# A change to a kernel

A Trainium2 kernel in Tile. Each change is traced through the code before it is run; then its result is given, and at the end why.

## The inputs

From the reference program:

~~~python
D_MODEL = 2048
BATCH = 1
SEQ = 256
DEPTH = 1
DEC_BATCH = 8
DEC_SEQ = 1
PAST_LEN = 2048
PAGE_SIZE = 128
HEAD_DIM = 64
ATT_WIDTH = D_MODEL // 2
N_Q_HEADS = ATT_WIDTH // HEAD_DIM
N_KV_HEADS = 4
GQA_GROUP = N_Q_HEADS // N_KV_HEADS
KV_WIDTH = N_KV_HEADS * HEAD_DIM
RWKV_WIDTH = D_MODEL - ATT_WIDTH
RWKV_HEADS = RWKV_WIDTH // HEAD_DIM
WINDOW = 128
BLOCK = 128
N_BUCKETS = 32
MAX_DISTANCE = 128
DECAY_LORA = 64
AAA_LORA = 64
GATE_LORA = 128
D_FF = 5504
ATT_COLS = ATT_WIDTH + 2 * KV_WIDTH
SHIFT_COLS = 3 * RWKV_WIDTH + DECAY_LORA + AAA_LORA + GATE_LORA
IN_COLS = ATT_COLS + SHIFT_COLS
RMS_EPS = 1e-5
GN_EPS = 64e-5
FFN_RES = 0.5
kernel_name = "hymba_swa_sink_rwkv7_macaron_step"
~~~

The reference program's inputs, by name, type and shape:

~~~text
x_prompt: float32 [1, 256, 2048]
x_sample: float32 [8, 1, 2048]
cache_k: float32 [1, 8, 128, 4, 64]
cache_v: float32 [1, 8, 128, 4, 64]
state_wkv: float32 [1, 8, 16, 64, 64]
state_shift: float32 [1, 8, 3328]
rel_bias: float32 [32, 16]
ffn1_norm: float32 [1, 2048]
ffn1_w_gate: float32 [1, 2048, 5504]
ffn1_w_up: float32 [1, 2048, 5504]
ffn1_w_down: float32 [1, 5504, 2048]
mix_norm: float32 [1, 2048]
w_in: float32 [1, 2048, 4864]
attn_sinks: float32 [1, 16]
shift_mu: float32 [1, 3328]
decay_w0: float32 [1, 1024]
decay_w2: float32 [1, 64, 1024]
aaa_a0: float32 [1, 1024]
aaa_a2: float32 [1, 64, 1024]
gate_g2: float32 [1, 128, 1024]
key_k: float32 [1, 1024]
key_a: float32 [1, 1024]
bonus_r_k: float32 [1, 16, 64]
ln_x_w: float32 [1, 1024]
ln_x_b: float32 [1, 1024]
w_out: float32 [1, 2048, 2048]
ffn2_norm: float32 [1, 2048]
ffn2_w_gate: float32 [1, 2048, 5504]
ffn2_w_up: float32 [1, 2048, 5504]
ffn2_w_down: float32 [1, 5504, 2048]
final_norm: float32 [2048]
~~~

## The kernel

This version passes the check below.

~~~python
import math
from contextlib import ExitStack, nullcontext
import numpy as np
import concourse.bass as bass
import concourse.tile as tile
from concourse import mybir
F32 = mybir.dt.float32
F32R = mybir.dt.float32r
AF = mybir.ActivationFunctionType
ALU = mybir.AluOpType
AX = mybir.AxisListType
P = 128
NP = 256
NB = 8
T = NP + NB
D = 2048
KD = 16
FF = 5504
NF = 43
NPAIR = 8
NSH = 26
NIN = 38
HALF = (slice(0, 64), slice(64, 128))
PARTS = [8, 7, 7, 7, 7, 7]
BATCH = [2, 2, 2, 2]
CH, NRAW, NHL = 4, 7, 7
NACC, NM = 3, 5
NS, NO, NY, NH, NT, NLD = 38, 8, 8, 40, 18, 6
NWARM = 7
NGM, NKR, NUV, NTT, NBT = 10, 5, 3, 2, 5
NSTEP = 2
DWAIT, RWAIT = (10, 9, 8, 8), (12, 11, 9, 10)
PW = (2, 1, 3, 2, 2)
ALPHA = math.exp(-0.5)
LKV = 26
SEQ = [('b', 0), ('b', 1), ('b', 2), ('b', 3), ('kv', 0), ('kv', 1), ('kv', 2), ('kv', 3), ('q', 0), ('q', 1), ('q', 2), ('q', 3), ('q', 4), ('q', 5), ('q', 6), ('q', 7)]
NSO = (12, 13)
PASS = [[0,1,2,3],[8,9,10,11,4,5],[6,7,12,13,14,15]]
VG1, VGM, VG2, VGF = 0, 16, 32, 48
VMU, VKK, VKA, VA0, VRK, VLW, VLB, VSK, VSD = 64, 90, 98, 106, 114, 122, 130, 138, 154
NVEC = 156
CID, CBO, CCM, CTR, CMK = 0, 128, 256, 384, 512
def body(tc, I, O):
    nc = tc.nc
    V, A, G, TE, SP = nc.vector, nc.scalar, nc.gpsimd, nc.tensor, nc.sync
    cnt = [0]
    def uid(s):
        cnt[0] += 1
        return f"{s}{cnt[0]}"
    def tt(e, out, a, b, op):
        return e.tensor_tensor(out=out, in0=a, in1=b, op=op)
    def stt(out, a, s, b, op0, op1):
        return V.scalar_tensor_tensor(out=out, in0=a, scalar=s, in1=b, op0=op0, op1=op1)
    def ts(e, out, a, s1, op0, s2=None, op1=None):
        k = {} if op1 is None else dict(op1=op1)
        e.tensor_scalar(out=out, in0=a, scalar1=s1, scalar2=s2, op0=op0, **k)
    def act(out, in_, f, **k):
        return A.activation(out=out, in_=in_, func=f, **k)
    def bc(ap, shape):
        return ap.broadcast_to(list(shape))
    def mm(out, lhsT, rhs, start=True, stop=True, **k):
        TE.matmul(out, lhsT, rhs, start=start, stop=stop, **k)
    def pairs(x):
        return x.rearrange("p (b a) -> p a b", a=2)
    def halves(x):
        return x.rearrange("p (a b) -> p a b", a=2)
    def woven(x):
        return x.rearrange("p (a b) -> p b a", a=2)
    tasks = []
    def tick(hold=()):
        for g in list(tasks):
            if g not in hold and next(g, tasks) is tasks:
                tasks.remove(g)
    def drain(only, hold=()):
        while any(g in only for g in tasks):
            tick(hold)
    def spawn(g):
        tasks.append(g)
        return g
    def pause(n):
        for _ in range(n):
            yield
    with ExitStack() as ctx:
        cp = ctx.enter_context(tc.tile_pool(name="cp", bufs=1))
        sp = ctx.enter_context(tc.tile_pool(name="sp", bufs=1))
        wp = ctx.enter_context(tc.tile_pool(name="wp", bufs=1))
        pp = ctx.enter_context(tc.tile_pool(name="pp", bufs=1, space=bass.MemoryType.PSUM))
        dp = ctx.enter_context(tc.tile_pool(name="dp", bufs=1, space=bass.MemoryType.DRAM))
        cur = [None]
        def slot(shape=(P, T), dt=F32, tag="s"):
            return sp.tile(list(shape), dt, tag=tag, bufs={"s": NS, "o": NO, "y": NY}[tag], name=uid(tag))
        def tmp(shape=(P, T), dt=F32):
            pool, n = cur[0]
            return pool.tile(list(shape), dt, tag="t", bufs=n, name=uid("t"))
        def acc():
            return pp.tile([P, 512], F32, tag="acc", bufs=NACC, name=uid("acc"))
        def mp():
            return pp.tile([P, 512], F32, tag="m", bufs=NM, name=uid("m"))
        def chunk(src, n, ahead=True):
            w = n * P
            with tc.high_priority() if ahead else nullcontext():
                raw = pre.pop(0) if pre else None
                ready = raw is not None
                if not ready:
                    raw = wp.tile([P, CH * P], F32, tag="raw", bufs=NRAW, name=uid("raw"))
                hi = wp.tile([P, CH * P], F32R, tag="hi", bufs=NHL, name=uid("hi"))
                lo = wp.tile([P, CH * P], F32R, tag="lo", bufs=NHL, name=uid("lo"))
                if not ready:
                    SP.dma_start(raw[:, :w], src)
                A.copy(hi[:, :w], raw[:, :w])
                cut = tt(V, lo[:, :w], raw[:, :w], hi[:, :w].bitcast(F32), ALU.subtract)
                cuts[:] = [cut.ins]
            return hi, lo
        pre, cuts, taken = [], [], []
        def gemm(ps, src, xs, step=None, rng=None, ahead=True):
            n = len(xs)
            for k0, k1 in [rng] if rng else [(k, min(n, k + CH)) for k in range(0, n, CH)]:
                hi, lo = chunk(src[:, k0 * P:k1 * P], k1 - k0, ahead)
                for k in range(k0, k1):
                    xh, xl = (woven(x) for x in xs[k])
                    o = ps[:, :T].rearrange("p (b a) -> p b a", a=2)
                    c = slice((k - k0) * P, (k - k0 + 1) * P)
                    mm(o, hi[:, c], xh, k == 0, False)
                    mm(o, hi[:, c], xl, False, False)
                    mm(o, lo[:, c], xh, False, k == n - 1)
                if step:
                    step()
        vec = cp.tile([P, NVEC], F32, name="vec")
        C = cp.tile([P, 640], F32, name="C")
        ss = cp.tile([P, NSH, NB], F32, name="ss")
        ones = cp.tile([P, P], F32, name="ones")
        G.memset(ones, 1.0)
        eps = cp.tile([P, 2], F32, name="eps")
        G.memset(eps[:, 0:1], 1e-5)
        G.memset(eps[:, 1:2], 64e-5)
        act(eps[:, 0:1], eps[:, 0:1], AF.Copy)
        warm = mp()
        for _ in range(NWARM):
            mm(warm[:, :P], ones, ones)
        def vc(i):
            return vec[:, i:i + 1]
        class Norm:
            def __init__(self, col, most=2, gain=None):
                self.col, self.most, self.xs, self.sums = col, most, [], [[], []]
                self.gain = gain
            def split(self, x, pin=False, tag="s", e=None):
                k = len(self.xs)
                g = vc(self.col + k) if self.gain is None else self.gain[:, k:k + 1]
                hi, lo = slot(dt=F32R, tag=tag), slot(dt=F32R, tag=tag)
                keep = tc.keep_in_program_order if pin else lambda i: i
                x = pairs(x)
                if e is None:
                    keep(act(halves(hi), x, AF.Copy, scale=g))
                else:
                    ts(e, halves(hi), x, g, ALU.mult)
                keep(stt(halves(lo), x, g, halves(hi).bitcast(F32), ALU.mult, ALU.subtract))
                self.xs.append((hi, lo))
            def square(self, x, e=0, pin=False):
                sq = slot(tag="o")
                keep = tc.keep_in_program_order if pin else lambda i: i
                if e:
                    keep(tt(V, sq, x, x, ALU.mult))
                else:
                    keep(act(sq, x, AF.Square))
                self.sums[e].append(sq)
                if len(self.sums[e]) == self.most:
                    a, b, *c = self.sums[e]
                    keep(tt((G, V)[e], b, b, a, ALU.add))
                    self.sums[e] = [b, *c]
            def rstd(self, r):
                ps = mp()
                p = self.sums[0] + self.sums[1]
                for i, q in enumerate(p):
                    mm(ps[:, :T], ones, q, i == 0, i == len(p) - 1)
                act(r, ps[:, :T], AF.Sqrt, scale=1.0 / D, bias=eps[:, 0:1])
                V.reciprocal(r, r)
                return r
        def early(pi):
            keep = tc.keep_in_program_order
            if pi == 1:
                keep(A.dma_start(vec, I["vec"]))
                keep(A.dma_start(C, I["cst"]))
                keep(A.dma_start(ss, I["shs"]))
        copies = [(n, c, b) for n, c in (("ks", "ck"), ("vs", "cv")) for b in range(NB)]
        def copy_one():
            n, c, b = copies.pop()
            tc.keep_in_program_order(A.dma_start(O[n][b, 0:127, :], I[c][b, 1:128, :]))
        def ffn(nrm, xr, gu, dn, nxt, load, begin=None, side=None):
            rstd = None
            f0 = 0
            for pi, nf in enumerate(PARTS):
                hs = [None] * nf
                late = []
                if begin:
                    early(pi)
                first = pi == 0
                if first:
                    banks = [acc() for _ in range(NACC)] + [mp() for _ in range(NM)]
                    n0 = len(banks) // 2
                    cutk = [0, 2, 4, 8, 12, KD, KD] if begin else [0, 4, 8, 12, KD, KD]
                    for k in range(cutk[1]):
                        load(k)
                    for k0, k1, k2 in zip(cutk, cutk[1:], cutk[2:]):
                        for i, ps in enumerate(banks):
                            xs = nrm.xs + [None] * (KD - len(nrm.xs))
                            gemm(ps, gu[i // 2, i % 2], xs, rng=(k0, k1), ahead=False)
                            k = k2 + i - len(banks)
                            if k >= k1:
                                load(k)
                            if begin:
                                begin(k0, i)
                    for f in range(n0):
                        raw = [tmp(), tmp()]
                        V.tensor_copy(raw[0], banks[2 * f][:, :T])
                        A.copy(raw[1], banks[2 * f + 1][:, :T])
                        late.append((f, *raw))
                for f in range(f0 + n0 if first else f0, f0 + nf):
                    pgu = [acc(), acc()]
                    if first and f == n0:
                        sq = iter(range(KD))
                        def step():
                            for k in [x for _, x in zip(range(2), sq)]:
                                nrm.square(xr[k], k % 2, True)
                    else:
                        step = None
                    if begin and pi and copies:
                        copy_one()
                    if side and pi:
                        next(side, None)
                    for ps, w in zip(pgu, (gu[f, 0], gu[f, 1])):
                        gemm(ps, w, nrm.xs, step)
                    last = f == f0 + nf - 1
                    if rstd is None:
                        rstd = nrm.rstd(tmp())
                    late.append((f, *(x[:, :T] for x in pgu)))
                    now = [late.pop()]
                    for _ in range(len(late) if last else min(len(late), 2 if first and f == n0 + 1 else 1)):
                        now.append(late.pop(0))
                    for j, pg, pu in now:
                        E = V if last else G
                        g = tmp()
                        tt(V, g, pg, rstd, ALU.mult)
                        s = tmp()
                        act(s, g, AF.Silu)
                        u = tmp()
                        tt(V, u, pu, rstd, ALU.mult)
                        tt(E, u, u, s, ALU.mult)
                        hi, lo = tmp(dt=F32R), tmp(dt=F32R)
                        A.copy(halves(hi), pairs(u))
                        tt(E, halves(lo), pairs(u), halves(hi).bitcast(F32), ALU.subtract)
                        hs[j - f0] = (hi, lo)
                if pi == len(PARTS) - 1:
                    nrm.xs = None
                for o in range(KD):
                    ps = acc()
                    gemm(ps, dn[o, :, f0 * P:(f0 + nf) * P], hs)
                    stt(xr[o], ps[:, :T], 0.5, xr[o], ALU.mult, ALU.add)
                    if pi == len(PARTS) - 1:
                        nxt(o)
                f0 += nf
        def first_ffn(n2):
            xr = []
            def load(k0):
                n1.split(xr[k0], k0 > 1, e=None if k0 else V)
            def nxt(o):
                n2.split(xr[o])
                n2.square(xr[o])
                A.dma_start(xsp[o], xr[o])
            with tc.tile_pool(name="f1", bufs=1) as fp:
                cur[0] = (fp, NH)
                keep = tc.keep_in_program_order
                def weights(i):
                    raw = wp.tile([P, CH * P], F32, tag="raw", bufs=NRAW, name=uid("raw"))
                    keep(SP.dma_start(raw[:, :2 * P], I["gu1"][i // 2, i % 2][:, :2 * P]))
                    pre.append(raw)
                def inputs(n):
                    xg = fp.tile([P, n, T], F32, name=f"xg{len(xr)}")
                    k = KD + len(xr) * T
                    keep(SP.dma_start(xg.rearrange("p k t -> p (k t)"), I["xT"][:, k:k + n * T]))
                    xr.extend(xg[:, j] for j in range(n))
                def begin(k0, i):
                    n = {(2, 0): 2, (2, 2): 2, (4, 1): 2, (4, 3): 2, (8, 1): 2, (8, 3): 2}.get((k0, i))
                    if n:
                        inputs(n)
                x0 = fp.tile([P, T + KD], F32, name="x0")
                keep(SP.dma_start(x0, I["xT"][:, :T + KD]))
                n1 = Norm(VG1, gain=x0[:, T:])
                xr.append(x0[:, :T])
                for i, n in enumerate((1, 0, 0, 0, 0, 2)):
                    weights(i)
                    if n:
                        inputs(n)
                ffn(n1, xr, I["gu1"], I["dn1"], nxt, load, begin)
        def dec_state(fp, XD):
            XR = fp.tile([P, 5, 64], F32, name="XR")
            ps = mp()
            for i in range(5):
                for h in range(2):
                    r = HALF[h]
                    mm(ps[r, i * 64:i * 64 + 64], XD[r, i, :, :], C[r, CID:CID + P][:, r])
            A.copy(XR, ps[:, :320].rearrange("p (c t) -> p c t", c=5))
            yield
            n = 4
            keep = tc.keep_in_program_order
            shp = (P, n, 64)
            def bj(i):
                return bc(XR[:, i:i + 1, :], shp)
            for k in range(64 // n):
                r = slice(k * n, k * n + n)
                S, t1, t2 = (fp.tile(list(shp), F32, tag="sd", bufs=9, name=uid("sd")) for _ in range(3))
                SP.dma_start(S, I["st"][:, r, :])
                yield
                keep(tt(V, t1, bc(XR[:, 3, r].unsqueeze(2), shp), bj(4), ALU.mult))
                keep(tt(V, S, S, bj(1), ALU.mult))
                keep(tt(V, t2, bc(XR[:, 0, r].unsqueeze(2), shp), bj(2), ALU.mult))
                keep(tt(V, S, S, t2, ALU.subtract))
                keep(tt(V, S, S, t1, ALU.add))
                yield
                SP.dma_start(O["wkvs"][:, r, :], S)
        def mixing(n2, n3, XD):
            with tc.tile_pool(name="mx", bufs=1) as mx:
                cur[0] = (mx, NT)
                return mixing_body(mx, n2, n3, XD)
        def mixing_body(mx, n2, n3, XD):
            def fix(shape, name):
                return mx.tile(list(shape), F32, name=name)
            def ring(shape, tag, bufs):
                return mx.tile(list(shape), F32, tag=tag, bufs=bufs, name=uid(tag))
            def load(src, shape):
                t = ring(shape, "ld", NLD)
                SP.dma_start(t, src)
                return t
            ident, bo, cm = C[:, CID:CID + P], C[:, CBO:CBO + P], C[:, CCM:CCM + P]
            tri, msk = C[:, CTR:CTR + P], C[:, CMK:CMK + P]
            shc = fix((P, NSH, NB + 1), "shc")
            wc = fix((P, NPAIR, 4), "wc")
            tw = fix((65, T), "tw")
            G.memset(tw[64:65, :], 1.0)
            rs = fix((P, T), "rs")
            PJ = [fix((P, 268), f"pj{i}") for i in range(3)]
            for pj in PJ:
                G.memset(pj[:, 0:1], 0.0)
            nmu = fix((P, NSH), "nmu")
            mu = vec[:, VMU:VMU + NSH]
            nka = fix((P, NPAIR), "nka")
            ts(G, nka, vec[:, VKA:VKA + NPAIR], -1.0, ALU.mult)
            ts(V, nmu, mu, -1.0, ALU.mult, 1.0, ALU.add)
            tt(V, ss, ss, bc(mu.unsqueeze(2), (P, NSH, NB)), ALU.mult)
            nbat = len(BATCH)
            scr = [dp.tile([BATCH[b] * 16, 1024], F32, tag=f"sa{b}", name=f"sa{b}") for b in range(nbat)]
            scr2 = [dp.tile([BATCH[b] * 16, 1024], F32, tag=f"sb{b}", name=f"sb{b}") for b in range(nbat)]
            mixed = [None] * 16
            have = [False]
            def win(t):
                ps = acc()
                gemm(ps, I["win"][t], n2.xs, tick)
                if not have[0]:
                    n2.rstd(rs)
                    have[0] = True
                return ps
            def shifted(t, d):
                ps = win(t)
                pj = PJ[t % 3]
                with tc.high_priority():
                    e = tt(V, pj[:, 1:1 + T], ps[:, :T], rs, ALU.mult)
                taken[:] = [e.ins]
                G.tensor_copy(shc[:, t, :], pj[:, NP:NP + NB + 1])
                act(d[:, :NP], pj[:, 0:NP], AF.Copy, scale=vc(VMU + t))
                A.copy(d[:, NP:], ss[:, t, :])
                stt(d, pj[:, 1:1 + T], nmu[:, t:t + 1], d, ALU.mult, ALU.add)
                return d
            la, sgl = fix((P, T), "la"), fix((P, T), "sgl")
            class Batch:
                pass
            def c4(x):
                return x[:, :NP].rearrange("p (c t) -> p c t", c=4)
            def prep(p, bt, k, xrr, xk, xv):
                lw = load(I["lw"][p], (P, 256))
                zp = mp()
                for tb in range(2):
                    mm(zp[:, tb * P:(tb + 1) * P], tw[0:65, tb * P:(tb + 1) * P], lw[0:65, 0:P])
                mm(zp[:, 256:264], lw[0:65, 0:P], tw[0:65, NP:T])
                ap = mp()
                mm(ap[:, :T], lw[:, P:2 * P], la)
                sg, a = tmp(), tmp()
                act(sg, zp[:, :T], AF.Sigmoid)
                act(a, ap[:, :T], AF.Sigmoid, bias=vc(VA0 + p))
                kk, b = tmp(), tmp()
                act(kk, xk, AF.Copy, scale=vc(VKK + p))
                act(b, kk, AF.Square)
                yield from pause(PW[0])
                nps = mp()
                mm(nps[:, :T], bo, b)
                cps = mp()
                for tb in range(2):
                    mm(cps[:, tb * P:(tb + 1) * P], sg[:, tb * P:(tb + 1) * P], tri)
                V.reciprocal(b, nps[:, :T])
                cv = cps[:, :NP].rearrange("p (c t) -> p c t", c=4)
                W, Wi = tmp((P, 4, 65)), tmp((P, 4, 64))
                G.memset(W[:, :, 0:1], 1.0)
                act(W[:, :, 1:65], cv, AF.Exp, scale=-ALPHA)
                act(Wi, cv, AF.Exp, scale=ALPHA)
                tc.keep_in_program_order(act(XD[:, 1, p, :], sg[:, NP:T], AF.Exp, scale=-ALPHA))
                G.tensor_copy(wc[:, p, :], W[:, :, 64])
                yield from pause(PW[1])
                rk = tmp((P, T + 2 * NB))
                stt(b, b, 1e24, kk, ALU.min, ALU.mult)
                tt(V, b, b, a, ALU.mult)
                act(a, a, AF.Identity, scale=vc(VKA + p), bias=nka[:, p:p + 1])
                kx = a
                stt(kx, a, 1.0, xk, ALU.add, ALU.mult)
                stt(rk[:, :T], xrr, vc(VRK + p), kx, ALU.mult, ALU.mult)
                yield
                BK, KR = ring((P, 4, 3, 64), "bk", 2), ring((P, 3, 4, 64), "kr", NKR)
                bt.KR[k] = KR
                stt(KR[:, 0], c4(kk), -1.0, W[:, :, 0:64], ALU.mult, ALU.mult)
                tt(V, KR[:, 1], c4(xrr), W[:, :, 1:65], ALU.mult)
                s4 = (P, 4, 2, 64)
                tt(V, BK[:, :, 0:3:2, :], bc(c4(b).unsqueeze(2), s4), bc(Wi.unsqueeze(2), s4), ALU.mult)
                tt(V, BK[:, :, 1, :], c4(kx), Wi, ALU.mult)
                for i, src in ((6, kk), (2, b), (3, xv), (4, kx), (5, xrr)):
                    G.tensor_copy(XD[:, i, p, :], src[:, NP:T])
                dq = rk[:, T:].rearrange("p (s b) -> p s b", s=2)
                tt(G, XD[:, 7, p, :], XD[:, 1, p, :], XD[:, 5, p, :], ALU.mult)
                tt(G, dq, XD[:, 2:5:2, p, :], bc(XD[:, 5:6, p, :], (P, 2, NB)), ALU.mult)
                st = [load(I["sT"][p, :, 4 * i:4 * i + 4], (P, 4, 64)) for i in range(2)]
                vp = mp()
                for tb in range(2):
                    TE.transpose(vp[:, tb * P:(tb + 1) * P], xv[:, tb * P:(tb + 1) * P], ident)
                for e in (1, 0):
                    for h in range(2):
                        A.copy(bt.UV[HALF[1 - h], e:4:2, k, HALF[h]],
                               vp[HALF[e], :256].rearrange("p (c t) -> p c t", c=2)[:, :, HALF[h]])
                yield from pause(PW[2])
                bps = mp()
                mm(bps[:, :T + 2 * NB], bo, rk)
                bv = rk[:, :T]
                bt.bv[k] = bv
                tt(V, bv, bps[:, :T], xv, ALU.mult)
                dps = [mp(), mp()]
                for i in range(NB):
                    for h in range(2):
                        r = HALF[h]
                        x = i // 2 * 2
                        mm(dps[i % 2][HALF[h ^ i % 2], x:x + 2], st[i // 4][r, i % 4, :], XD[r, 6:8, p, i])
                dv = [d[:, 0:NB].rearrange("p (b s) -> p s b", s=2) for d in dps]
                A.copy(XD[:, 0:7:6, p, 0:NB:2], dv[0])
                for h in range(2):
                    A.copy(XD[HALF[h], 0:7:6, p, 1:NB:2], dv[1][HALF[1 - h]])
                tt(V, dq, bps[:, T:T + 2 * NB].rearrange("p (s b) -> p s b", s=2), XD[:, 0:4:3, p, :], ALU.mult)
                tt(V, dq[:, 0], XD[:, 6, p, :], dq[:, 0], ALU.subtract)
                tt(V, XD[:, 7, p, :], dq[:, 0], dq[:, 1], ALU.add)
                yield
                gps = [mp(), mp()]
                for c in range(4):
                    for h in range(2):
                        r = HALF[h]
                        mm(gps[h][:, c * P:(c + 1) * P], BK[r, c, h:h + 2, :], KR[r, 0:2, c, :])
                for h in range(2):
                    gm = ring((P, 4, P), "gm", NGM)
                    bt.Gm[k][h] = gm
                    tt(V, gm, gps[h].rearrange("p (c t) -> p c t", c=4), bc(msk.unsqueeze(1), (P, 4, P)), ALU.mult)
                    for blk in range(2):
                        x = blk * 32
                        SP.dma_start(
                            scr[bt.i].rearrange("(h b k c) (s t) -> h b k s c t", h=2, b=2, c=4, s=32)[h, blk, k],
                            gm[h * 64 + x:h * 64 + x + 32, :, x:x + 32])
                    yield
                kp = mp()
                for tb in range(2):
                    TE.transpose(kp[:, tb * P:(tb + 1) * P], KR[:, 0, 2 * tb:2 * tb + 2, :], ident)
                for e in range(2):
                    for h in range(2):
                        A.copy(KR[HALF[h], 0, e:4:2, :],
                               kp[HALF[e], :256].rearrange("p (c t) -> p c t", c=2)[:, :, HALF[h]])
                bp = mp()
                for c in range(4):
                    TE.transpose(bp[:, c * P:(c + 1) * P], BK[:, c, 0:2, :], ident)
                bp = bp.rearrange("p (c t) -> p c t", c=4)
                BT = ring((P, 4, P), "BT", NBT)
                A.copy(BT[:, :, HALF[0]], bp[:, :, HALF[0]])
                for h in range(2):
                    A.copy(BT[HALF[h], :, HALF[1]], bp[HALF[1 - h], :, HALF[1]])
                bt.BT[k] = BT
                gv = mp()
                for c in range(4):
                    for h in (1, 0):
                        r, o = HALF[h], HALF[1 - h]
                        mm(gv[r, c * 64:c * 64 + 64], bt.Gm[k][h][o, c, 0:64], bt.UV[o, c, k, r])
                A.copy(KR[:, 2], gv[:, :256].rearrange("p (c t) -> p c t", c=4))
                yield
                bt.left -= 1
            def newbatch(i):
                bt = Batch()
                n = BATCH[i]
                bt.i, bt.n, bt.left, bt.p0 = i, n, n, sum(BATCH[:i])
                bt.KR, bt.bv = [None] * n, [None] * n
                bt.Gm = [[None, None] for _ in range(n)]
                bt.BT = [None] * n
                bt.UV = ring((P, 4, n, P), "uv", NUV)
                return bt
            def chain(bt):
                n = bt.n
                while bt.left:
                    yield
                nr = n * 16
                ng = P // nr
                if ng == 3:
                    ng = 2
                nj = 32 // ng
                X = ring((ng * nr, 32, 32), "X", 1)
                Y = ring((ng * nr, nj, 32), "Xt", 1)
                for g in range(ng):
                    r = slice(g * nr, (g + 1) * nr)
                    SP.dma_start(X[r], scr[bt.i].rearrange("r (s t) -> r s t", s=32))
                    G.tensor_copy(Y[r], X[r, g:32:ng, :])
                TT = ring((P, n * 4, 64), "TT", NTT)
                for h in range(2):
                    G.memset(TT[h * 64 + 32:h * 64 + 64, :, 0:32], 0.0)
                yield from pause(DWAIT[bt.i])
                for s in range(1, 31):
                    m, w = -(-s // ng), 31 - s
                    t = ring((ng * nr, m, w), "st", 2)
                    shp = (ng * nr, m, w)
                    with tc.issue_after((taken if s == 1 else cuts)[0]):
                        tt(V, t, bc(X[:, s:s + 1, s + 1:], shp), bc(Y[:, :m, s:s + 1], shp), ALU.mult)
                    tt(V, Y[:, :m, s + 1:], Y[:, :m, s + 1:], t, ALU.add)
                    if s % NSTEP == 0:
                        yield
                for g in range(ng):
                    d = Y[g * nr:(g + 1) * nr].rearrange("p j t -> p (j t)")
                    G.memset(d[:, g:nj * 32:32 + ng], 1.0)
                for g in range(ng):
                    SP.dma_start(scr2[bt.i].rearrange("r (j g t) -> g r j t", g=ng, t=32)[g], Y[g * nr:(g + 1) * nr])
                yield from pause(1)
                for h in range(2):
                    for blk in range(2):
                        x = h * 64 + blk * 32
                        SP.dma_start(TT[x:x + 32, :, blk * 32:blk * 32 + 32],
                                     scr2[bt.i].rearrange("(h b m) (s t) -> h b s m t", h=2, b=2, s=32)[h, blk])
                yield from pause(RWAIT[bt.i])
                TN = ring((P, n * 4, 32), "TN", 1)
                for h in range(2):
                    with tc.issue_after(taken[0]):
                        V.transpose(TN[h * 64:h * 64 + 32], TT[h * 64:h * 64 + 32, :, 0:32])
                yield
                def sub(h, x):
                    return slice(h * 64 + x * 32, h * 64 + x * 32 + 32)
                def quads(k):
                    return slice(k * 4, k * 4 + 4), slice(k * P, k * P + P)
                ps = mp()
                for c in range(4):
                    for k in range(n):
                        for h in range(2):
                            j = k * 4 + c
                            mm(ps[sub(h, 1 - k), j * 32:j * 32 + 32],
                               bt.Gm[k][h][sub(h, 0), c, 32:64], TN[sub(h, 0), j, :])
                zs = ring((P, n * 4, 32), "zs", 1)
                for k in range(n):
                    c, x = quads(k)
                    for h in range(2):
                        A.copy(zs[sub(h, 1), c], ps[sub(h, 1 - k), x].rearrange("p (c t) -> p c t", t=32))
                yield
                ps = mp()
                for c in range(4):
                    for k in range(n):
                        for h in range(2):
                            j = k * 4 + c
                            mm(ps[sub(h, k), j * 32:j * 32 + 32], zs[sub(h, 1), j, :], TT[sub(h, 1), j, 32:64])
                for k in range(n):
                    c, x = quads(k)
                    for h in range(2):
                        A.copy(TT[sub(h, 0), c, 32:64], ps[sub(h, k), x].rearrange("p (c t) -> p c t", t=32))
                yield
                Ys = [slot(tag="y") for _ in range(n)]
                uv = bt.UV
                W, PT = ring((P, n, 3, 64), "W", 1), ring((P, n, 3, 64), "PT", 1)
                N = ring((P, n, 4, 64), "N", 1)
                pW, pU = mp(), mp()
                for k in range(n):
                    for c in range(4):
                        j = k * 4 + c
                        for ps, a, m in (pW, 0, 0), (pU, 2, 1):
                            for h in range(2):
                                if a or c:
                                    mm(ps[HALF[h ^ m], j * 64:j * 64 + 64], TT[HALF[h], j, :],
                                       bt.KR[k][HALF[h], a, c, :])
                pW, pU = (ps.rearrange("p (k c t) -> p k c t", k=n, c=4) for ps in (pW, pU))
                for h in range(2):
                    A.copy(uv[HALF[h], :, :, HALF[h]].rearrange("p c k t -> p k c t"), pU[HALF[1 - h]])
                A.copy(W, pW[:, :, 1:4, :])
                yield
                pP, pG = mp(), mp()
                for k in range(n):
                    for c in range(1, 4):
                        x = (k * 3 + c - 1) * 64
                        for h in range(2):
                            r = HALF[h]
                            mm(pP[HALF[1 - h], x:x + 64], W[r, k, c - 1, :], bt.BT[k][r, c, r])
                        for h in range(2):
                            r = HALF[h]
                            mm(pG[r, x:x + 64], W[r, k, c - 1, :], bt.Gm[k][h][r, c, 64:128])
                pP, pG = (ps[:, :n * 192].rearrange("p (k c t) -> p k c t", k=n, c=3) for ps in (pP, pG))
                for h in (1, 0):
                    A.copy(PT[HALF[h]], pP[HALF[1 - h]])
                for k in range(n):
                    tt(V, bt.KR[k][:, 1, 1:4, :], pG[:, k], bt.KR[k][:, 1, 1:4, :], ALU.add)
                pN, pY = mp(), mp()
                for k in range(n):
                    for c in range(4):
                        x = (k * 4 + c) * 64
                        for h in range(2):
                            r = HALF[h]
                            mm(pN[r, x:x + 64], bt.BT[k][:, c, r], uv[:, c, k, r])
                for k in range(n):
                    for c in range(4):
                        x = (k * 4 + c) * 64
                        for h in range(2):
                            r = HALF[h]
                            mm(pY[HALF[1 - h], x:x + 64], uv[:, c, k, r], bt.Gm[k][h][:, c, 64:128],
                               k + c == 0, c == 0, skip_group_check=True)
                tt(V, N, pN[:, :n * 256].rearrange("p (k c t) -> p k c t", k=n, c=4),
                   bc(wc[:, bt.p0:bt.p0 + n, :].unsqueeze(3), (P, n, 4, 64)), ALU.mult)
                yield
                yield
                S = N[:, :, 0, :]
                for c in range(1, 4):
                    ps = mp()
                    for k in reversed(range(n)):
                        for h in range(2):
                            r = HALF[h]
                            mm(ps[r, k * 64:k * 64 + 64], PT[r, k, c - 1, :], S[r, k])
                        for h in range(2):
                            r = HALF[h]
                            x = (k * 4 + c) * 64
                            mm(pY[HALF[1 - h], x:x + 64], S[r, k], bt.KR[k][r, 1, c, :], False, True,
                               skip_group_check=True)
                    Z, Sn = ring((P, n, 64), "Z", 2), ring((P, n, 64), "S", 3)
                    for k in range(n):
                        stt(Z[:, k], S[:, k], wc[:, bt.p0 + k, c:c + 1], N[:, k, c, :], ALU.mult, ALU.add)
                    for k in range(n):
                        stt(Sn[:, k], ps[:, k * 64:k * 64 + 64], wc[:, bt.p0 + k, c:c + 1], Z[:, k], ALU.mult, ALU.add)
                    S = Sn
                    yield
                for k in range(n):
                    for h in range(2):
                        A.copy(Ys[k][HALF[h], :NP], pY[HALF[1 - h], k * NP:(k + 1) * NP])
                    A.copy(Ys[k][:, NP:T], XD[:, 7, bt.p0 + k, :])
                for k in range(n):
                    A.dma_start(O["wkvp"][bt.p0 + k], S[:, k])
                g2s = [load(I["g2"][bt.p0 + k], (P, P)) for k in range(n)]
                gps = []
                gs = [gnorm(Ys[k]) for k in range(n)]
                for _ in range(PW[3] + 1):
                    for g in gs:
                        next(g)
                    yield
                for k in range(n):
                    p, o = bt.p0 + k, Ys[k]
                    gp = mp()
                    mm(gp[:, :T], g2s[k], sgl)
                    stt(o, o, vc(VLW + p), bt.bv[k], ALU.mult, ALU.add)
                    stt(o, o, vc(VLB + p), gp[:, :T], ALU.add, ALU.mult)
                    mixed[p] = o
                yield
            def gnorm(y):
                yp = mp()
                mm(yp[:, :T], cm, y)
                r = tmp()
                act(r, yp[:, :T], AF.Square)
                yield from pause(PW[3])
                vp = mp()
                mm(vp[:, :T], bo, r)
                act(r, vp[:, :T], AF.Sqrt, scale=1.0 / 64, bias=eps[:, 1:2])
                V.reciprocal(r, r)
                tt(V, y, yp[:, :T], r, ALU.mult)
                yield
            kT, vT, Vt = [None] * 2, [None] * 2, [None] * 2
            kvn = [None] * 2
            def kvtask(w, p, x):
                A.dma_start(O[("kp", "vp")[w]][p], x[:, P:NP])
                yield
                tp = mp()
                TE.transpose(tp[0:8, 256:384], x[:, NP:T], ident)
                if w:
                    for tb in range(2):
                        TE.transpose(tp[:, tb * P:(tb + 1) * P], x[:, tb * P:(tb + 1) * P], ident)
                    Vt[p] = slot((P, 2, P))
                    A.copy(Vt[p], tp[:, :256].rearrange("p (c t) -> p c t", c=2))
                if p == 0:
                    kvn[w] = tmp((8, 256))
                A.copy(kvn[w][:, p * P:(p + 1) * P], tp[0:8, 256:384])
                if p:
                    A.dma_start(O[("ks", "vs")[w]][:, 127, :], kvn[w])
                    if w:
                        A.dma_start(vnd, kvn[w])
                        spawn(dec_load(0, [bat[-2]]))
            def softmax(s, mxv, sinks, n):
                nm, sm, es = (ring((P, 2), "st" + x, 6) for x in "abc")
                ts(V, nm[:, :n], mxv[:, :n], -1.0, ALU.mult)
                for j in range(n):
                    act(s[j], s[j], AF.Exp, bias=nm[:, j:j + 1], accum_out=sm[:, j:j + 1])
                act(es[:, :n], nm[:, :n], AF.Exp, bias=sinks)
                tt(V, sm[:, :n], sm[:, :n], es[:, :n], ALU.add)
                V.reciprocal(sm[:, :n], sm[:, :n])
                ts(G, s[0], s[0], sm[:, 0:1], ALU.mult)
                A.mul(s[1], s[1], sm[:, 1:2])
            def attend(t, q):
                p = t // 4
                bs = [load(I["bias"][(2 * p + h) * 4 + t % 4], (P, 256)) for h in range(2)]
                yield
                sc = []
                spp = [mp(), mp()]
                for h in range(2):
                    r = HALF[h]
                    mm(spp[h][:, 0:256], q[r, P:NP], kT[p][r, 0:NP])
                for h in range(2):
                    r = HALF[h]
                    mm(spp[h][:, 256:384], q[r, 0:P], kT[p][r, 0:P])
                for h, sps in enumerate(spp):
                    head = (2 * p + h) * 4 + t % 4
                    s1, s0 = tmp((P, 256)), tmp((P, P))
                    mxv = ring((P, 2), "mxv", 6)
                    for s, a, b, j in ((s1, sps[:, 0:256], bs[h], 0), (s0, sps[:, 256:384], bs[h][:, P:256], 1)):
                        V.tensor_tensor_reduce(out=s, in0=a, in1=b, op0=ALU.add, op1=ALU.max, scale=1.0,
                                               scalar=vc(VSK + head), accum_out=mxv[:, j:j + 1])
                    softmax([s1, s0], mxv, vc(VSK + head), 2)
                    sc.append((s1, s0))
                    yield
                yield from pause(PW[4])
                pt = []
                for s1, s0 in sc:
                    tp = mp()
                    TE.transpose(tp[:, 0:P], s0, ident)
                    TE.transpose(tp[:, P:2 * P], s1[:, 0:P], ident)
                    TE.transpose(tp[:, 2 * P:3 * P], s1[:, P:256], ident)
                    pa, pb = tmp((P, 256)), tmp((P, P))
                    A.copy(pa, tp[:, 0:256])
                    V.tensor_copy(pb, tp[:, 256:384])
                    pt.append((pa, pb))
                    yield
                yield
                op = mp()
                for h in range(2):
                    mm(op[HALF[h], 0:256], Vt[p][:, 0, HALF[h]], pt[h][0], True, False)
                for h in range(2):
                    mm(op[HALF[h], P:256], Vt[p][:, 1, HALF[h]], pt[h][1], False, True)
                A.copy(q[:, :NP], op[:, :NP])
                mixed[8 + t] = q
            vnd = dp.tile([NB, 256], F32, tag="vnd", name="vnd")
            dk, dv, db, vr, qb = ([None] * 2 for _ in range(5))
            def dec_load(p, after):
                while any(g in tasks for g in after):
                    yield
                dk[p], dv[p] = ring((P, NB, P), "uv", NUV), ring((P, NB, P), "uv", NUV)
                dm = ring((P, 3, 256), "bk", 2)
                qb[p], vr[p], db[p] = (dm[:, i] for i in range(3))
                qb[p] = qb[p].rearrange("p (b x) -> p b x", b=NB)
                vr[p] = vr[p].rearrange("p (s x) -> p s x", s=2)
                db[p] = db[p][:, 0:129]
                SP.dma_start(dk[p], I["kc"][p])
                SP.dma_start(dv[p], I["cw"][p])
                SP.dma_start(db[p], I["bd"][p])
                G.memset(qb[p], 0.0)
                src = vnd.rearrange("(s g) d -> g s d", s=2)
                for g in range(4):
                    SP.dma_start(vr[p][g * 32:g * 32 + 32],
                                 bc(src[g:g + 1, :, p * P:(p + 1) * P], (32, 2, P)))
            def dec_attend(p, qs):
                while dk[p] is None:
                    yield
                for i, q in enumerate(qs):
                    for h in range(2):
                        G.tensor_copy(qb[p][HALF[h], :, h * 4 + i], q[HALF[h], NP:T])
                yield
                yield
                sps = mp()
                for b in range(NB):
                    g, x = b % 4 * 32, b // 4 * 129
                    mm(sps[g:g + 32, x:x + P], qb[p][:, b], dk[p][:, b])
                for b in range(NB):
                    g, x = b % 4 * 32, b // 4 * 129 + P
                    mm(sps[g:g + 32, x:x + 1], qb[p][:, b], kT[p][:, NP + b:NP + b + 1])
                dm = ring((P, 768), "bk", 2)
                s = dm[:, 0:258].rearrange("p (s x) -> p s x", s=2)
                pt = dm[:, 258:514].rearrange("p (s x) -> p s x", s=2)
                od = dm[:, 514:546].rearrange("p (i b) -> p i b", i=4)
                mxv = ring((P, 2), "mxv", 6)
                for j in range(2):
                    V.tensor_tensor_reduce(out=s[:, j], in0=sps[:, j * 129:j * 129 + 129], in1=db[p], op0=ALU.add,
                                           op1=ALU.max, scale=1.0, scalar=vc(VSD + p), accum_out=mxv[:, j:j + 1])
                softmax([s[:, 0], s[:, 1]], mxv, vc(VSD + p), 2)
                yield
                yield
                tp = mp()
                for j in range(2):
                    TE.transpose(tp[:, j * P:(j + 1) * P], s[:, j, 0:P], ident)
                A.copy(pt, tp[:, 0:2 * P].rearrange("p (s x) -> p s x", s=2))
                yield
                op = mp()
                for b in range(NB):
                    g, j = b % 4 * 32, b // 4
                    mm(op[g:g + 32, j * P:(j + 1) * P], pt[:, j, g:g + 32], dv[p][:, b])
                oa = tmp((P, 2, P))
                for j in range(2):
                    stt(oa[:, j], vr[p][:, j], s[:, j, P:P + 1], op[:, j * P:(j + 1) * P], ALU.mult, ALU.add)
                yield
                tq = mp()
                for j in range(2):
                    TE.transpose(tq[:, j * P:(j + 1) * P], oa[:, j], ident)
                tv = tq[:, :2 * P].rearrange("p (b x) -> p x b", b=NB)
                for h in range(2):
                    A.copy(od[HALF[h]], tv[HALF[h], h * 4:h * 4 + 4, :])
                for i, q in enumerate(qs):
                    G.tensor_copy(q[:, NP:T], od[:, i])
            shifted(0, la)
            act(tw[0:64, :], la[0:64, :], AF.Tanh)
            shifted(1, sgl)
            act(sgl, sgl, AF.Sigmoid)
            bat, att, bts, qs = [], [], [], []
            for kind, i in SEQ:
                if kind == "b":
                    bt = newbatch(i)
                    for k in range(BATCH[i]):
                        p = bt.p0 + k
                        x = [shifted(2 + 3 * p + j, tmp()) for j in range(3)]
                        spawn(prep(p, bt, k, *x))
                    bat.append(spawn(chain(bt)))
                    bts.append(bt)
                    if len(bat) == len(BATCH):
                        A.dma_start(O["sh"], shc)
                elif kind == "kv":
                    w, p = i // 2, i % 2
                    ps = win(LKV + i)
                    x = slot()
                    (kT, vT)[w][p] = x
                    with tc.high_priority():
                        e = tt(V, x, ps[:, :T], rs, ALU.mult)
                    taken[:] = [e.ins]
                    spawn(kvtask(w, p, x))
                else:
                    ps = win(LKV + 4 + i)
                    q = slot(tag="o")
                    with tc.high_priority():
                        e = stt(q, ps[:, :T], 0.125, rs, ALU.mult, ALU.mult)
                    taken[:] = [e.ins]
                    qs.append(q)
                    att.append([spawn(attend(i, q))])
                    if i % 4 == 3:
                        p = i // 4
                        d = spawn(dec_attend(p, qs[4 * p:]))
                        for a in att[4 * p:]:
                            a.append(d)
                        if p == 0:
                            spawn(dec_load(1, [bat[-1], d]))
            n2.xs = None
            xr = [slot() for _ in range(KD)]
            for o in range(KD):
                SP.dma_start(xr[o], xsp[o])
            def split(i):
                hi, lo = slot(dt=F32R), slot(dt=F32R)
                m = pairs(mixed[i])
                A.copy(halves(hi), m)
                tt(V, halves(lo), m, halves(hi).bitcast(F32), ALU.subtract)
                mixed[i] = (hi, lo)
            def need(ks):
                return [bat[k // 2] for k in ks if k < 8] + [g for k in ks if k > 7 for g in att[k - 8]]
            k0 = 0
            for pi, ks in enumerate(PASS):
                now = need(ks)
                drain(now, [g for g in tasks if g not in now])
                with tc.high_priority():
                    for k in ks:
                        split(k)
                for o in range(KD):
                    ps = acc()
                    gemm(ps, I["wout"][o, :, k0 * P:(k0 + len(ks)) * P], [mixed[k] for k in ks], tick)
                    with tc.high_priority():
                        tt(V, xr[o], ps[:, :T], xr[o], ALU.add)
                    if pi == len(PASS) - 1 and o < CH:
                        n3.split(xr[o], tag="y")
                for k in ks:
                    mixed[k] = None
                k0 += len(ks)
            return xr
        def second_ffn(n3, xr, XD):
            fin = Norm(VGF, 3)
            def load(k):
                if k >= CH:
                    n3.split(xr[k], True, "o" if k in NSO else "s")
            with tc.tile_pool(name="f2", bufs=1) as fp:
                cur[0] = (fp, NH)
                ys = [fp.tile([P, 4, T], F32, tag="y", bufs=4, name=uid("y")) for _ in range(4)]
                rt = fp.tile([88, 8], F32, name="rt")
                def nxt(o):
                    fin.square(xr[o])
                    if o == 0:
                        act(rt[:, 7:8], fin.sums[0][0][0:88, 0:1], AF.Sqrt)
                    act(ys[o // 4][:, o % 4], xr[o], AF.Copy, scale=vc(VGF + o))
                side = dec_state(fp, XD)
                ffn(n3, xr, I["gu2"], I["dn2"], nxt, load, False, side)
                assert next(side, side) is side
                p = fin.sums[0]
                sm, rp, rq, hot = (mp() for _ in range(4))
                for i, q in enumerate(p):
                    for j in range(3):
                        mm(sm[0:88, j:j + 1], q[:, j * 88:j * 88 + 88], ones[:, 0:1], i + j == 0, i > 0,
                           skip_group_check=True)
                for _ in range(4):
                    mm(hot[:, :P], ones, p[1][:, :P])
                act(rt[:, 0:3], sm[0:88, 0:3], AF.Sqrt, scale=1.0 / D, bias=eps[0:88, 0:1])
                V.reciprocal(rt[:, 0:3], rt[:, 0:3])
                for r in (rp, rq):
                    for j in range(3):
                        mm(r[:, j * 88:j * 88 + 88], bc(rt[:, j:j + 1], (88, P)), C[0:88, CID:CID + 88])
                rs = fp.tile([P, T], F32, name="rs")
                A.copy(rs, rq[:, :T])
                for i, (o, n) in enumerate(((0, 1), (1, 1), (2, 2), (12, 1), (4, 4), (13, 1), (8, 2), (14, 1), (10, 2), (15, 1))):
                    y = ys[o // 4][:, o % 4:o % 4 + n]
                    e, r = (V, rp[:, :T]) if o < 12 else (G, rs)
                    tt(e, y, y, bc(r.unsqueeze(1), (P, n, T)), ALU.mult)
                    (SP, A)[i % 2].dma_start(O["yT"][:, o:o + n, :], y)
        xsp = [dp.tile([P, T], F32, tag=f"xsp{o}", name=f"xsp{o}") for o in range(KD)]
        n2, n3 = Norm(VGM), Norm(VG2)
        first_ffn(n2)
        with tc.tile_pool(name="dx", bufs=1) as dx:
            XD = dx.tile([P, 8, NPAIR, NB], F32, name="XD")
            second_ffn(n3, mixing(n2, n3, XD), XD)
OUTS = dict(yT=(P, KD, T), kp=(2, P, P), vp=(2, P, P), ks=(NB, P, 256), vs=(NB, P, 256),
            wkvp=(NPAIR, P, 64), wkvs=(P, 64, 64), sh=(P, NSH, NB + 1))
def _sources():
    att, o = 1536, []
    t = lambda s: np.arange(s, s + P)
    o += [t(att + 3072), t(att + 3200)]
    for p in range(8):
        o += [t(att + j * 1024 + p * P) for j in range(3)]
    o += [t(1024), t(1152), t(1280), t(1408)]
    for q in range(8):
        o.append(_qcols(q))
    return np.concatenate(o)
def _qcols(t):
    p, i = t // 4, t % 4
    return np.concatenate([np.arange(h * 64, h * 64 + 64) for h in (8 * p + i, 8 * p + 4 + i)])
def _buckets():
    n = np.arange(0, 129)
    large = 16 + (np.log(np.maximum(n, 1) / 16.0) / math.log(8.0) * 16).astype(np.int64)
    return np.where(n < 16, n, np.minimum(large, 31))
def layout(i):
    c = np.ascontiguousarray
    f4 = np.float32
    x = np.concatenate([i["x_prompt"][0].T, i["x_sample"][:, 0].T], 1).reshape(KD, P, T).transpose(1, 0, 2)
    a = {"xT": c(np.concatenate([x[:, 0], i["ffn1_norm"][0].reshape(KD, P).T, x[:, 1:].reshape(P, -1)], 1))}
    for n in (1, 2):
        f = lambda w: w.reshape(KD, P, NF, P).transpose(2, 1, 0, 3).reshape(NF, P, D)
        a[f"gu{n}"] = c(np.stack([f(i[f"ffn{n}_w_gate"][0]), f(i[f"ffn{n}_w_up"][0])], 1))
        a[f"dn{n}"] = c(i[f"ffn{n}_w_down"][0].reshape(NF, P, KD, P).transpose(2, 1, 0, 3).reshape(KD, P, FF))
    cols = _sources()
    a["win"] = c(i["w_in"][0][:, cols].reshape(KD, P, NIN, P).transpose(2, 1, 0, 3).reshape(NIN, P, D))
    rows = np.concatenate([1024 + k * P + np.arange(P) if k < 8 else _qcols(k - 8) for ks in PASS for k in ks])
    a["wout"] = c(i["w_out"][0][rows].reshape(KD, P, KD, P).transpose(2, 1, 0, 3).reshape(KD, P, D))
    v = lambda x: x.reshape(-1, P).T
    sc = cols[:NSH * P] - 1536
    heads = np.array([[(2 * p + min(x // 4, 1)) * 4 + x % 4 for g in range(4) for x in range(32)] for p in range(2)])
    a["vec"] = c(np.concatenate([
        v(i["ffn1_norm"][0]), v(i["mix_norm"][0]), v(i["ffn2_norm"][0]), v(i["final_norm"]),
        v(i["shift_mu"][0][sc]), v(i["key_k"][0]), v(i["key_a"][0]), v(i["aaa_a0"][0]),
        v(i["bonus_r_k"][0].reshape(-1)), v(i["ln_x_w"][0]), v(i["ln_x_b"][0]),
        np.broadcast_to(i["attn_sinks"][0], (P, 16)), i["attn_sinks"][0][heads].T], 1))
    e64 = np.kron(np.eye(2), np.ones((64, 64)))
    s, t = np.arange(64)[:, None], np.arange(64)[None, :]
    m = np.concatenate([s < t, s <= t], 1)
    a["cst"] = c(np.concatenate([np.eye(P), e64, np.eye(P) - e64 / 64, np.kron(np.eye(2), s <= t),
                                 np.concatenate([m, m], 0)], 1).astype(f4))
    a["shs"] = c(i["state_shift"][0][:, sc].reshape(NB, NSH, P).transpose(2, 1, 0))
    lw = np.zeros((8, P, 256), f4)
    lw[:, :64, :P] = i["decay_w2"][0].reshape(64, 8, P).transpose(1, 0, 2)
    lw[:, 64, :P] = i["decay_w0"][0].reshape(8, P)
    lw[:, 64:, P:] = i["aaa_a2"][0].reshape(64, 8, P).transpose(1, 0, 2)
    a["lw"] = lw
    a["g2"] = c(i["gate_g2"][0].reshape(P, 8, P).transpose(1, 0, 2))
    bk = _buckets()
    dist = P + np.arange(P)[:, None] - np.arange(2 * P)[None, :]
    ok = (dist >= 0) & (dist <= P)
    rb = i["rel_bias"][bk[np.clip(dist, 0, P)]].transpose(2, 0, 1)
    a["bias"] = c(np.where(ok[None], rb, f4(-1e30)))
    a["bd"] = c(i["rel_bias"][bk[P - np.arange(129)]].T[heads])
    ck, cv = i["cache_k"][0], i["cache_v"][0]
    a["ck"], a["cv"] = c(ck.reshape(NB, P, 256)), c(cv.reshape(NB, P, 256))
    a["kc"] = c(ck.reshape(NB, P, 2, P).transpose(2, 3, 0, 1))
    a["cw"] = c(cv.reshape(NB, P, 2, P).transpose(2, 1, 0, 3))
    a["sT"] = c(i["state_wkv"][0].reshape(NB, 8, 2, 64, 64).transpose(1, 2, 4, 0, 3).reshape(8, P, NB, 64))
    a["st"] = c(i["state_wkv"][0].reshape(NB, 8, 2, 64, 64).transpose(2, 1, 0, 3, 4).reshape(P, 64, 64))
    return a
def unlay(o):
    y = o["yT"].transpose(2, 1, 0).reshape(T, D)
    kv = lambda x: np.ascontiguousarray(x.reshape(2, 2, 64, P).transpose(3, 0, 1, 2)).reshape(1, 1, P, 4, 64)
    wp = o["wkvp"].reshape(16, 64, 64).transpose(0, 2, 1)[None, None]
    ws = o["wkvs"].reshape(2, 8, NB, 64, 64).transpose(2, 1, 0, 3, 4).reshape(1, NB, 16, 64, 64)
    sh = np.empty((9, NSH * P), np.float32)
    sh[:, _sources()[:NSH * P] - 1536] = o["sh"].transpose(2, 1, 0).reshape(9, NSH * P)
    c = np.ascontiguousarray
    return (c(y[None, :NP]), c(y[NP:, None]), kv(o["kp"]), kv(o["vp"]), c(wp), c(sh[None, None, 0]),
            c(o["ks"].reshape(1, NB, P, 4, 64)), c(o["vs"].reshape(1, NB, P, 4, 64)), c(ws), c(sh[None, 1:]))
def kernel(**inputs):
    import concourse.bacc as bacc
    from concourse.bass_utils import run_bass_kernel_spmd
    arrays = layout({k: np.asarray(v) for k, v in inputs.items()})
    nc = bacc.Bacc("TRN2", target_bir_lowering=False, num_devices=1, dynamic_dma_scratch_size=1024)
    I = {k: nc.dram_tensor("in_" + k, v.shape, mybir.dt.from_np(v.dtype), kind="ExternalInput").ap()
         for k, v in arrays.items()}
    O = {k: nc.dram_tensor("out_" + k, s, F32, kind="ExternalOutput").ap() for k, s in OUTS.items()}
    with tile.TileContext(nc, schedule_with_timeline_sim=True) as tc:
        body(tc, I, O)
    r = run_bass_kernel_spmd(nc, [{"in_" + k: v for k, v in arrays.items()}], core_ids=[0])
    return unlay({k: np.asarray(r.results[0]["out_" + k]) for k in OUTS})
~~~

## The check

Each version is built for the chip and then run in the instruction-level simulator with its race detector on. The run must end, and the outputs must be finite and agree with the reference within bounds. A version can fail by a data race, a semaphore race, a deadlock, NaN or inf, wrong values, a read of memory that it has not written, or a refusal by the build. The simulator fills memory that was never written with NaN and refuses most reads of bytes that still belong to an earlier tile. Tile gives a tile its slot at its first write; tiles of one tag take their slots in the order in which the code first writes them, while other ready work may be reordered; a deadlock over slots is found when the kernel is built.

## Change 1, to the kernel above

~~~diff
--- before.py
+++ after.py
@@ -621,8 +621,7 @@
                                k + c == 0, c == 0, skip_group_check=True)
                 tt(V, N, pN[:, :n * 256].rearrange("p (k c t) -> p k c t", k=n, c=4),
                    bc(wc[:, bt.p0:bt.p0 + n, :].unsqueeze(3), (P, n, 4, 64)), ALU.mult)
-                yield
-                yield
+                yield from pause(3)
                 S = N[:, :, 0, :]
                 for c in range(1, 4):
                     ps = mp()
~~~

### Trace

1. The diff has one hunk, in `chain`. Two bare `yield`s become `yield from pause(3)`, so the generator hands back control three times between the N multiply and the `c` loop. No shape, operand, semaphore or new tile is involved. What moves is the code position of everything later in `chain`: the `ps = mp()` tiles (tag "m", 5 banks), `Z`, `Sn`, the last reads of `bt.KR` (tag "kr", `NKR` = 5), the end of `pY`, and `gnorm`. Code position matters because tiles of one tag are first written in code order.

2. Tick clock. `win` calls `gemm(..., tick)` over 16 k-tiles in chunks of 4, so each projected tile gives 4 ticks, and tile t owns ticks 4t to 4t+3. `prep` p is spawned after tile 4+3p, so its first call is at tick 20+12p. With `PW` = (2,1,3,...) its calls are: 0 zp/ap, 2 nps/cps, 3 rk, 4 BK/KR/vp, 7 bps/dps, 8 gps, 9 second gm, 10 kp/bp/gv, 11 `bt.left -= 1`. Prep 0 thus runs at ticks 20–31, prep 5 at 80–91, prep 7 at 104–115.

3. Chain 0 is spawned just after prep 1 and passes `while bt.left` at tick 43. `DWAIT[0]` = 10 puts s=1,2 at tick 53 and s=29,30 at 67. The scr2 stores fall at 68 and the TT loads at 69. `RWAIT[0]` = 12 puts TN at 81, then zs at 82, TT's second copy at 83, W at 84, and pP/pG/pN/pY at 85. Before the change c=1,2,3 fall at ticks 87, 88, 89; after it, at 88, 89, 90.

4. Do single-buffer rings now collide between chains? Chain 1 reaches pN at 107, chain 2 at 128 and chain 3 at 153. Chain 0's last `N` read is at 90 and its end near 95. `N`, `W`, `PT` and `Z` of successive chains stay apart. The uv tile's last reads are in the tick-85 segment, which did not move. These close.

5. Does "kr" still turn over? KR tiles are first written at 24+12p: ticks 24, 36, 48, 60, 72, 84. The sixth, KR5, is written by `stt(KR[:, 0], ...)` at tick 84 and needs one of the five slots. KR2 and KR3 belong to chain 1 (pN at 107) and KR4 to chain 2, so the first that can be freed are KR0 and KR1. Their last read is in chain 0's c=3: `mm(pY[HALF[1 - h], x:x + 64], S[r, k], bt.KR[k][r, 1, c, :], False, True, ...)`. KR5's write must be scheduled after that, though it is earlier in code. Reordering permits this unless something in chain 0 waits on KR5.

6. What waits on KR5? Prep 5's call 8, tick 88: `gps = [mp(), mp()]`, first written by `mm(gps[h][...], BK[r, c, h:h + 2, :], KR[r, 0:2, c, :])`. So two "m" tiles cannot have their first write before KR5 exists, and every "m" tile later in code must follow them. Chain 0 is earlier than prep 5 in `tasks`, so within tick 88 its code precedes prep 5's.

7. Old order: c=1 `ps` at 87, c=2 `ps` at 88 before gps, c=3 `ps` at 89 after gps. The last KR0/KR1 read, pY at c=3, needs only `S` from c=2, made from the c=2 `ps`. It does not need the c=3 `ps`. So KR0 could be released, KR5 written, gps written, then the c=3 `ps`. No cycle there.

8. New order: c=1 `ps` at tick 88 before gps, c=2 `ps` at tick 89 after gps, c=3 at 90. Now the pY read at c=3 needs `Sn` of c=2, which comes from `stt(Sn[:, k], ps[...], ...)` over the c=2 `ps`. That tile may be first written only after gps. Gps needs KR5, KR5 needs KR0 or KR1 released, and both need the c=3 pY matmul. The loop closes: KR5 → c=3 pY → Sn(c=2) → ps(c=2) → gps → KR5.

9. Can another slot break it? KR2 and KR3 are read by chain 1's c loop (110–112), whose "m" tiles also follow gps. KR4's reader, chain 2, comes later still. A free PSUM bank does not help, since the order of first writes is the obstacle.

10. Values and waits elsewhere: no arithmetic changes and `drain` still runs the chains to their ends. The forecast is a deadlock over slots, certain on any schedule because it rests on data edges and tag order alone, found while building.

Verdict before the run: it deadlocks (chance of passing: 4 in 100).

### Result

The version deadlocked.

~~~text
DeadlockException: Deadlock detected!
Tile kr2657_13282 (needed by I-13283, InstTensorScalarPtr from kernel.py::53) is waiting for a slot of tag 'kr' of pool 'mx' (bufs=5); all of that tag's slots are held by kr2239_11178, kr2310_11546, kr2383_11926, kr2470_12342, kr2557_12776.
Tile TT2939_14790 (needed by I-14791, InstMemset from kernel.py::519) is waiting for a slot of tag 'TT' of pool 'mx' (bufs=2); all of that tag's slots are held by TT2524_12621, TT2728_13693.
Tile ld2870_14442 (needed by I-14443, InstDMACopy from kernel.py::331) is waiting for a slot of tag 'ld' of pool 'mx' (bufs=6); all of that tag's slots are held by ld2720_13663, ld2721_13665, ld2734_13725, ld2766_13870, ld2767_13872, ld2822_14171.
Tile hi3412_16797 (needed by I-16800, InstTensorCopy from kernel.py::110) is waiting for a slot of tag 'hi' of pool 'wp' (bufs=7); all of that tag's slots are held by hi3334_16423, hi3348_16491, hi3367_16606, hi3380_16650, hi3384_16670, hi3392_16711, hi3402_16754.
Tile raw3459_17031 (needed by I-17034, InstDMACopy from kernel.py::109) is waiting for a slot of tag 'raw' of pool 'wp' (bufs=7); all of that tag's slots are held by raw3411_16796, raw3421_16836, raw3426_16862, raw3432_16892, raw3438_16920, raw3445_16959, raw3449_16979.
If the tiles on a line above must be live at the same time, raise bufs= for their tag or give some of them another tag.
  line 1011, in kernel: with tile.TileContext(nc, schedule_with_timeline_sim=True) as tc:
~~~

## Trying a fix

Step 8 found this loop: `kr2657_13282` is KR5, the five holders are KR0 to KR4. A repair must put chain 0's c=2 `ps` before prep 5's `gps` again; taking the added tick out of `RWAIT` does so without another 3072-byte slot.

~~~diff
--- before.py
+++ after.py
@@ -30,5 +30,5 @@
 NGM, NKR, NUV, NTT, NBT = 10, 5, 3, 2, 5
 NSTEP = 2
-DWAIT, RWAIT = (10, 9, 8, 8), (12, 11, 9, 10)
+DWAIT, RWAIT = (10, 9, 8, 8), (11, 10, 8, 9)
 PW = (2, 1, 3, 2, 2)
 ALPHA = math.exp(-0.5)
~~~

`pause(3)` stays. In chain 0 TN moves to tick 80 and pN to 84, so c=1, 2, 3 return to 87, 88, 89 and c=2 again precedes `gps` within tick 88. The other chains' c loops and tails also keep their passing ticks, so `bt.bv` is held no longer. Only TN through N come one tick earlier; their single-buffer predecessors are long read. The remaining risk is an unforeseen order of "m" tiles among the attention tasks, which looks small. Chance of passing: 91 in 100.

The patched version passed the check.

The run confirms that the build completes and the check passes with `pause(3)` kept; the patched version was not run on a chip. The patch cures the fault but gives up the c loop's later position. By count `RWAIT[0]` suffices against this loop; no entry was tested alone. "A repair must put chain 0's c=2 `ps` before prep 5's `gps` again" is too strong: a sixth `kr` slot would also open the loop, if it fits.

## Why change 1 failed

The rule that decides is the check's own: tiles of one tag are first written in code order, across all generators. A free PSUM bank therefore does not let the c=2 `ps` pass `gps`. The message prints the `kr` wait but no "m" tile, so that link is read from the code. In the passing kernel c=2 stood at tick 88, and chain 0 runs before `prep` 5 within a tick, which protected these lines.

On a chip. The build stops while the instructions are being ordered, so no program exists and nothing reaches a chip.

The trace in hindsight. The forecast was right for the right cause. Steps 6 to 8 decided it, and their ticks hold on a recount.

The result settles that reordering finds no way round and that the five earlier `kr` tiles are the holders. The TT, ld, hi and raw lines are likely consequences.

The patched version agrees with this: with the three yields kept and c=2 of chain 0 back at tick 88, the build completes. As it lowers all four `RWAIT` entries at once, it does not show which are needed. For chain 1 the count finds no need: without its entry c=2 falls at tick 111, before `gps` of `prep` 7 at 112.

To carry over. When a yield is added or removed in interleaved generators that share a tag, recount which first writes swap places. Then ask whether the first write of a tile now placed earlier needs, directly or through its inputs, a slot whose last reader depends on a tile of that tag now placed later.
